# A change to a kernel

A Trainium2 kernel in Tile. Each change is traced through the code before it is run; then its result is given, and at the end why.

## The inputs

From the reference program:

~~~python
D_MODEL = 1024
BATCH = 1
SEQ = 512
DEPTH = 1
DEC_BATCH = 1
DEC_SEQ = 64
PAST_LEN = 512
CHUNK = 64
HEAD_DIM = 64
N_HEADS = D_MODEL // HEAD_DIM
RWKV_W = N_HEADS * HEAD_DIM
LORA_W = 64
LORA_A = 64
LORA_G = 128
SHIFT_W = 3 * RWKV_W + LORA_W + LORA_A + LORA_G
GMLP_W = D_MODEL
GMLP_CHUNK = 128
GMLP_GC = 128
GMLP_GROUPS = GMLP_W // GMLP_GC
IN_W = SHIFT_W + 2 * GMLP_W + 2 * D_MODEL
D_FF = -(-8 * D_MODEL // (3 * 256)) * 256
RMS_EPS = 1e-6
GN_EPS = 64e-5
LN_EPS = 1e-5
kernel_name = "rwkv7_gmlp_griffin_merge_stream_step"
_drawn_inputs = setup_inputs
def setup_inputs(seed: int = 0) -> dict:
    key = jax.random.key(seed)
    ks = jax.random.split(key, 32)
    nrm = lambda k, shape, s: jax.random.normal(k, shape, jnp.float32) * s
    L = DEPTH
    return {
        "x_prompt": nrm(ks[0], (BATCH, SEQ, D_MODEL), 1.0),
        "x_sample": nrm(ks[1], (DEC_BATCH, DEC_SEQ, D_MODEL), 1.0),
        "state_shift": nrm(ks[2], (L, DEC_BATCH, 1, SHIFT_W), 1.0),
        "state_wkv": nrm(ks[3], (L, DEC_BATCH, N_HEADS, HEAD_DIM, HEAD_DIM), 0.1),
        "g_pre_mix": 1.0 + nrm(ks[4], (L, D_MODEL), 0.05),
        "w_in": nrm(ks[5], (L, D_MODEL, IN_W), D_MODEL ** -0.5),
        "mu_shift": jax.random.uniform(ks[6], (L, SHIFT_W), jnp.float32),
        "w0": jax.random.uniform(ks[7], (L, RWKV_W), jnp.float32, -4.0, -0.5),
        "w_lora_w": nrm(ks[8], (L, LORA_W, RWKV_W), 0.5 * LORA_W ** -0.5),
        "a0": nrm(ks[9], (L, RWKV_W), 0.1),
        "w_lora_a": nrm(ks[10], (L, LORA_A, RWKV_W), 0.5 * LORA_A ** -0.5),
        "w_lora_g": nrm(ks[11], (L, LORA_G, RWKV_W), LORA_G ** -0.5),
        "k_k": 0.85 + nrm(ks[12], (L, RWKV_W), 0.05),
        "k_a": 1.0 + nrm(ks[13], (L, RWKV_W), 0.05),
        "r_k": nrm(ks[14], (L, N_HEADS, HEAD_DIM), 0.1),
        "gn_g": 1.0 + nrm(ks[15], (L, RWKV_W), 0.05),
        "gn_b": nrm(ks[16], (L, RWKV_W), 0.01),
        "ln_v_g": 1.0 + nrm(ks[17], (L, GMLP_W), 0.05),
        "ln_v_b": nrm(ks[18], (L, GMLP_W), 0.01),
        "w_spatial": nrm(ks[19], (L, GMLP_GROUPS, GMLP_CHUNK, GMLP_CHUNK), GMLP_CHUNK ** -0.5),
        "b_spatial": 1.0 + nrm(ks[20], (L, GMLP_GROUPS, GMLP_CHUNK), 0.05),
        "w_proj_a": nrm(ks[21], (L, RWKV_W, D_MODEL), RWKV_W ** -0.5),
        "w_proj_b": nrm(ks[22], (L, GMLP_W, D_MODEL), GMLP_W ** -0.5),
        "w_o": nrm(ks[23], (L, D_MODEL, D_MODEL), D_MODEL ** -0.5),
        "g_post_mix": 1.0 + nrm(ks[24], (L, D_MODEL), 0.05),
        "g_pre_ffn": 1.0 + nrm(ks[25], (L, D_MODEL), 0.05),
        "w_gate": nrm(ks[26], (L, D_MODEL, D_FF), D_MODEL ** -0.5),
        "w_up": nrm(ks[27], (L, D_MODEL, D_FF), D_MODEL ** -0.5),
        "w_down": nrm(ks[28], (L, D_FF, D_MODEL), D_FF ** -0.5),
        "g_post_ffn": 1.0 + nrm(ks[29], (L, D_MODEL), 0.05),
    }
def setup_inputs(seed=0):
    import zlib
    import numpy as np
    out = dict(_drawn_inputs(seed))
    spreads = {}
    factors = {'gn_g': 3.276, 'gn_b': 27.933, 'ln_v_b': 5.817, 'b_spatial': 2.839}
    for name, (base, spread) in spreads.items():
        noise = np.random.default_rng([zlib.crc32(name.encode()), seed]).standard_normal(out[name].shape)
        drawn = base * np.exp(spread * noise) if base else spread * noise
        out[name] = __import__('jax').numpy.asarray(drawn.astype(out[name].dtype))
    for name, factor in factors.items():
        out[name] = (out[name] * factor).astype(out[name].dtype)
    return out
~~~

## The kernel

This version passes the check below. Parts that the changes do not touch are left out, as marked.

~~~python
import numpy as np
import concourse.bass as bass
from concourse import mybir
F32 = mybir.dt.float32
F32R = mybir.dt.float32r
ACT = mybir.ActivationFunctionType
ALU = mybir.AluOpType
AX = mybir.AxisListType
PSUM = bass.MemoryType.PSUM
P = 128
D = 1024
TS = 64
TP = 512
T = TS + TP
HALF = T // 2
NH = 16
HD = 64
NPAIR = NH // 2
NCH = T // 64
SHIFT_W = 3328
D_FF = 2816
NFF = D_FF // P
KD = D // P
RMS_EPS = 1e-6
GN_EPS = 64e-5
LN_EPS = 1e-5
CDEC = float(np.exp(-0.5))
WB = 3
# ... lines 29 to 37 stand in the diff
ZOFF = 448
BLK_R, BLK_K, BLK_V, BLK_DW, BLK_DG = 0, 8, 16, 24, 25
BLK_U, BLK_GV, BLK_GA, BLK_GB = 26, 34, 42, 50
VEC = {}
# ... lines 42 to 84 left out
    lo = np.stack([np.concatenate([ww, ww]), np.concatenate([wa, wa]), wg])
# ... lines 86 to 91 left out
OUTS = {
# ... lines 93 to 101 left out
    st = lambda v: np.asarray(v).reshape(NH, HD, HD).transpose(0, 2, 1)[None, None]
# ... lines 103 to 107 left out
class Weave:
    def __init__(self):
        self.now = 0.0
        self.events = {}
        self.items, self.queue, self.cur = [], [], None
    def signal(self, *ev):
        self.events[ev] = self.now
    def ready(self, w):
        if isinstance(w, tuple):
            ev, lat = w
            return self.events[ev] + lat if ev in self.events else None
        return w
# ... lines 120 to 143 left out
    def run(self, *streams):
        waits = {s: 0.0 for s in streams}
        while waits if streams else True:
            go, first = None, None
            for s in waits:
                t = self.ready(waits[s])
                if t is not None and t <= self.now:
                    go = s
                    break
                if t is not None:
                    first = t if first is None else min(first, t)
            if go is not None:
                try:
                    w = next(go)
                    waits[go] = w if isinstance(w, tuple) else self.now + w
                except StopIteration:
                    del waits[go]
                continue
            if self.cur is None:
                self.cur = self.begin()
            if self.cur is not None:
                try:
                    if not next(self.cur):
                        continue
                except StopIteration:
                    self.cur = None
                    continue
            if first is None:
                assert not streams, "no stream can go on"
                return
            self.now = first
def layer(tc, I, O):
    from contextlib import ExitStack
    nc = tc.nc
    pe, dve, act, pool, sp = nc.tensor, nc.vector, nc.scalar, nc.gpsimd, nc.sync
    f = lambda t: t.bitcast(F32)
    def mk(name, **kw):
        es = ExitStack()
        return es, es.enter_context(tc.tile_pool(name=name, bufs=1, **kw))
    ps_es, psum = mk("ps", space=PSUM)
    nb = {"d": 2, "a": 2}
    c_es, cp = mk("const")
    w_es, wp = mk("weights")
    cst = cp.tile([P, NCST], F32, name="cst")
    vec = cp.tile([P, NVEC], F32, name="vec")
    ident = cst[:, C_ID:C_ID + P]
    bones = cst[:, C_ONES:C_ONES + P]
    mask = cst[:, C_MASK:C_MASK + P]
    tril = cst[:, C_TRIL:C_TRIL + P]
    x0 = cst[0:3 * NU, C_X0:C_X0 + 11 * 32]
    one = cst[:, C_ONE:C_ONE + 1]
    V = lambda n, j=0: vec[:, VEC[n] + j:VEC[n] + j + 1]
    VS = lambda n, k: vec[:, VEC[n]:VEC[n] + k]
    ps2 = lambda name: psum.tile([P, 1024], F32, tag="d", bufs=nb["d"], name=name)
    ps1 = lambda name: psum.tile([P, 512], F32, tag="a", bufs=nb["a"], name=name)
    ps1c = lambda name, tag="pc": psum.tile([P, 512], F32, tag=tag, bufs=1, name=name)
    flat = lambda ps: ps[:, OFF:OFF + T]
    zflat = lambda ps: ps[:, ZOFF:ZOFF + T]
    HS = (slice(0, HALF), slice(HALF, T))
    HALVES = ((OFF, OFF + HALF, 0, HALF), (512, 512 + HALF, HALF, T))
    clk = Weave()
    def mmul(out, lhsT, rhs, **kw):
        n = 1
        for d in rhs.shape[1:]:
            n *= d
        clk.now += n * (1 if rhs.dtype == F32R else 4) / 2400
        return pe.matmul(out, lhsT, rhs, **kw)
    def mtrans(out, in_, idn):
        clk.now += in_.shape[0] * 4 / 2400
        return pe.transpose(out, in_, idn)
    def wraw(src):
# ... lines 215 to 224 stand in the diff
            c1 = min(c0 + 512, cols)
            keep(pool.tensor_tensor(lo[:, c0:c1], raw[:, c0:c1], f(hi[:, c0:c1]), ALU.subtract))
        return hi, lo
    def wload(src):
# ... lines 229 to 234 stand in the diff
        for n, (w, x) in enumerate(((hi, xh), (hi, xl), (lo, xh))):
            for h in halves:
                o0, o1, t0, t1 = HALVES[h]
                dst = ps[:, o0:o1] if outs is None else outs[h]
                mmul(dst, w[:, ws], x[k][:, t0:t1], start=k == 0 and n == 0, stop=k == kts - 1 and n == 2)
    def dense(ps, wsrc, xh, xl, kts=KD):
        for k0 in range(0, kts, KD):
            wb = wload(wsrc[:, k0 * P:min(k0 + KD, kts) * P])
# ... lines 243 to 250 stand in the diff
        else:
            act.activation(hi, src, ACT.Copy, scale=scale)
            dve.scalar_tensor_tensor(lo, src, scale, f(hi), ALU.mult, ALU.subtract)
        return hi, lo
    GRP = [(0, 64)] + [(64 + 128 * n, 128) for n in range(4)]
    def rstd_cols(out, m, sq, starts, s=None):
# ... lines 257 to 263 stand in the diff
    dve.memset(chalf, 0.5)
    mhalf = cp.tile([P, 10], F32, name="mhalf")
    dve.memset(mhalf, -0.5)
    d_ga = tc.dram_tile([8, P, T], F32, name="d_ga")
    d_gb = tc.dram_tile([8, P, T], F32, name="d_gb")
    d_u = tc.dram_tile([8, P, T], F32, name="d_u")
    d_oa = tc.dram_tile([8, P, T], F32, name="d_oa")
# ... lines 271 to 276 stand in the diff
        def body(ws):
            ps = ps2("pj")
            for k in range(KD):
                for h in range(2):
# ... lines 281 to 286 left out
    def shift_block(name, base, p_):
        def done(ps):
            EV[p_][name] = shifted(base + p_, name, ps=ps)
            clk.signal(name, p_)
        after = ("elem", p_ - 1) if p_ > 0 else None
# ... lines 292 to 298 stand in the diff
                act.activation(st, flat(ps), ACT.Copy)
            sp.dma_start(dst[j], st)
        return project(base + j, done, need)
    def gv_quarter(qd):
        def body(ws):
            for j, (t0, n) in enumerate(GRP):
                dst = ps2("gv")[0:n, 0:256]
                for k in range(KD):
                    hi, lo = ws[k // 4]
                    wsl = slice((k % 4) * 256, (k % 4) * 256 + 256)
# ... lines 309 to 319 stand in the diff
            if p_ > 0 or nm == "v":
                clk.items.append(shift_block(nm, b, p_))
        for _ in range(FILL[p_]):
            clk.items.append(spill(*fillers.pop(0)))
    clk.items += [gv_quarter(qd) for qd in range(4)]
    clk.items += [spill(*x_, need=("chain", NPAIR - 1)) for x_ in fillers]
    def shifted(blk, tag, pieces=None, ps=None, tp=None):
# ... lines 327 to 332 left out
        else:
            src = o
            for ps, hs in pieces:
                dve.tensor_tensor(o[:, hs], ps, rs0[:, hs], ALU.mult)
            act.activation(shc[:, blk, :], o[:, TS - 1:T:T - TS], ACT.Copy)
        act.activation(q[:, 1:T + 1], src, ACT.Copy, scale=V("mu", blk))
        act.activation(q[:, 0:TS + 1:TS], first[:, blk, :], ACT.Copy)
        with tc.high_priority(HPO):
# ... lines 341 to 347 stand in the diff
    x, uh, ul, wf = [], [], [], []
    for k in range(KD):
        t = xp.tile([P, T], F32, name=f"x{k}")
# ... lines 351 to 356 left out
    first = cp.tile([P, 26, 2], F32, name="first")
# ... lines 358 to 389 left out
    with tc.manual_schedule(engines={mybir.EngineType.PE}):
        rb = ps2("rb")
# ... lines 392 to 403 left out
        for k in range(1, KD):
            mm(pk, wf[2], uh, ul, k, KD)
        kr = []
        for ps in (pk, None):
# ... lines 408 to 414 stand in the diff
    xw = shifted(BLK_DW, "r", list(zip(pf[0], HS)), tp=xp)
    tw = xp.tile([P, T], F32, tag="v", name="tw")
    act.activation(tw[0:64], xw[0:64], ACT.Tanh)
# ... lines 418 to 425 left out
    act.activation(tg, xg, ACT.Tanh, scale=0.5)
    dve.tensor_scalar(tg, tg, 0.5, 0.5, ALU.mult, ALU.add)
    dgh, dgl = split(lp, tg, "dg")
    hh, hl = [], []
    for k in range(KD):
        t = xp.tile([P, T], F32, tag="xsq", bufs=4, name="xn")
        dve.scalar_tensor_tensor(t, x[k], V("g_pre_mix", k), rs0, ALU.mult, ALU.mult)
        a, b = split(hp, t, f"h{k}")
# ... lines 434 to 439 stand in the diff
    def lora_raw(hp_):
        raw = lp.tile([P, 3 * P], F32, tag="lraw", bufs=1, name="lraw")
        sp.dma_start(raw, I["w_lora"][hp_].rearrange("p a b -> p (a b)"))
        return raw
    def lora_w(raw, pin=True):
        parts = []
        keep = tc.keep_in_program_order if pin else lambda ins: ins
# ... lines 447 to 453 left out
    def elementwise(E):
        hp_ = E["hp"]
# ... lines 456 to 461 left out
        for dst, w0, own, xx, b0 in ((sgf, 0, slice(0, 64), dwr, 0), (ta, 128, slice(64, 128), dar, 8)):
# ... lines 463 to 468 left out
        act.activation(sgf, sgf, ACT.Identity, scale=0.5, bias=chalf)
# ... lines 470 to 476 left out
        act.activation(EN, L, ACT.Exp, scale=CDEC)
# ... lines 478 to 482 left out
        act.activation(q2, k, ACT.Square, scale=V("k_k", hp_))
        aq = ep.tile([P, T], F32, tag="aq", name="aq")
        act.activation(aq, ta, ACT.Identity, scale=nkk[:, hp_:hp_ + 1], bias=nkk[:, hp_:hp_ + 1])
        act.activation(ta, ta, ACT.Identity, scale=hka[:, hp_:hp_ + 1], bias=omka[:, hp_:hp_ + 1])
# ... lines 487 to 491 left out
        for j, (t0, _) in enumerate(GRP):
# ... lines 493 to 513 left out
        r3 = r.rearrange("p (c t) -> p c t", t=64)
# ... lines 515 to 564 left out
        SV = rp.tile([P, NCH, 2, HD], F32, tag="SV", bufs=2, name="SV")
# ... lines 566 to 577 left out
        for h in range(2):
            rows = slice(64 - 64 * h, 128 - 64 * h)
            act.activation(ZV[rows, :, h, :], SV[rows, :, h, :], ACT.Copy)
            rows = slice(64 * h, 64 * h + 64)
            act.activation(SV[rows, 0, h, :], s0[rows, hp_, :], ACT.Copy)
# ... lines 583 to 589 stand in the diff
            mmul(sb[:, 0:HALF], bones, rk[:, hs], start=True, stop=True)
            dve.tensor_tensor(bonus[:, hs], sb[:, 0:HALF], v[:, hs], ALU.mult)
            yield LAT["bo"]
# ... lines 593 to 596 left out
    def inverse(E):
# ... lines 598 to 605 left out
        with tc.high_priority(UPR):
            tmp = rp.tile([n, 96], F32, tag="Xt", name="Xt")
            for s in range(0, 31):
                w, r = 31 - s, s // 3 + 1
                t3 = tmp[:, 0:r * w].rearrange("u (j t) -> u j t", t=w)
                ins = dve.tensor_tensor(t3, X[:, 0:r, s:s + 1].broadcast_to([n, r, w]), M[:, s:s + 1, s + 1:32].broadcast_to([n, r, w]), ALU.mult)
# ... lines 612 to 642 left out
        for h in range(2):
            a0 = 64 * h
            src = pp[a0:a0 + 32, 0:NCH * 32].rearrange("p (c t) -> p c t", t=32)
            act.activation(AB[a0:a0 + 32, :, 32:64], src, ACT.Copy)
# ... lines 647 to 653 stand in the diff
        for c in range(NCH + 1):
            if c < NCH:
                pc = ps1c("pc")
# ... lines 657 to 681 left out
            for h in range(2):
                dst = Sf[HR[h], 0 if c == 0 else 1, :] if c in (0, NCH - 1) else SV[HR[h], c + 1, h, :]
# ... lines 684 to 686 left out
            yield LAT["S"]
        E["Y"] = Y
        clk.signal("chain", hp_)
# ... lines 690 to 707 stand in the diff
            dve.tensor_tensor(yn[0:64, 0, h, :], y[rows, 0, :], mb[rows, 0].broadcast_to([64, HD]), ALU.mult)
            for par in range(2):
# ... lines 710 to 716 stand in the diff
                t0, n = GRP[j]
                mtrans(pt[:, t0 - c0:t0 - c0 + n], yn[0:n, j].rearrange("p h v -> p (h v)"), ident[0:n, 0:n])
            act.activation(o[:, c0:c1], pt[:, 0:c1 - c0], ACT.Identity, scale=V("gn_g", hp_), bias=V("gn_b", hp_))
            yield LAT["to1"]
        dve.tensor_tensor(o, o, E["bonus"], ALU.add)
        yield LAT["g"]
        for hs in HS:
            ps = ps1("g")
            for n, (w, xx) in enumerate(((lh, dgh), (lh, dgl), (ll, dgh))):
                mmul(ps[:, 0:HALF], w, xx[:, hs], start=n == 0, stop=n == 2)
            dve.tensor_tensor(o[:, hs], o[:, hs], ps[:, 0:HALF], ALU.mult)
# ... lines 728 to 733 stand in the diff
                yield (("elem", p_ - 1), 0.0)
# ... lines 735 to 743 stand in the diff
            yield from inverse(EV[p_])
    def chain_all():
        for p_ in range(NPAIR):
            yield (("inv", p_), LAT["ch0"])
            yield (("elem", p_), LAT["ch1"])
            yield from chain(EV[p_])
    def fin_all():
# ... lines 751 to 974 stand in the diff
def kernel(**inputs):
    import concourse.bacc as bacc
    import concourse.tile as tile
# ... lines 978 to 980 left out
    I = {k[3:]: nc.dram_tensor(k, v.shape, mybir.dt.from_np(v.dtype), kind="ExternalInput").ap() for k, v in arrays.items()}
    O = {k: nc.dram_tensor(f"out_{k}", s, F32, kind="ExternalOutput").ap() for k, s in OUTS.items()}
# ... lines 983 to 986 left out
~~~

## The check

Each version is built for the chip and then run in the instruction-level simulator with its race detector on. The run must end, and the outputs must be finite and agree with the reference within bounds. A version can fail by a data race, a semaphore race, a deadlock, NaN or inf, wrong values, a read of memory that it has not written, or a refusal by the build. The simulator fills memory that was never written with NaN and refuses most reads of bytes that still belong to an earlier tile. Tile gives a tile its slot at its first write; tiles of one tag take their slots in the order in which the code first writes them, while other ready work may be reordered; a deadlock over slots is found when the kernel is built.

## Change 1, to the kernel above

~~~diff
--- before.py
+++ after.py
@@ -29,9 +29,11 @@
 HPO = 3000
 TCKW = dict(schedule_with_timeline_sim=True)
 UPR = 0
-FILL = (3, 3, 3, 3, 3, 3, 3, 1)
+OAE = (0, 0, 0, 0, 0, 0, 0, 0)
+FILL = (3, 3, 3, 3, 3, 3, 2, 0)
 LAT = {
     "z0": 5.0, "z": 1.3, "n2": 4.0, "rnb": 2.5, "am0": 3.0, "am": 0.6, "tb0": 3.0, "tb": 0.6, "tv0": 2.5, "tv": 0.6, "bo0": 1.5, "bo": 0.6,
+    "ln": 1.5, "oa": 4.5, "oaj": 0.8, "z1": 1.0, "zz": 2.9, "rs": 1.5, "rb": 2.6, "f": 1.0, "f0": 2.0, "sq": 0.45,
     "M": 7.0, "U": 27.0, "mp": 1.8, "mu": 1.5, "ch0": 1.5, "ch1": 1.5, "W": 0.9, "Z": 0.9, "S": 0.9, "gn1": 2.7, "gn2": 3.2, "to": 2.7, "to1": 0.6, "g": 1.5,
 }
 OFF = 224
@@ -215,10 +217,9 @@
         raw = wp.tile([P, KD * P], F32, tag="raw", bufs=2, name="raw")
         sp.dma_start(raw[:, :src.shape[1]], src)
         return raw, src.shape[1]
-    def wsplit(rawc, pin=False):
+    def wsplit(rawc, pin=False, own=None):
         raw, cols = rawc
-        hi = wp.tile([P, KD * P], F32R, tag="whi", bufs=WB, name="whi")
-        lo = wp.tile([P, KD * P], F32R, tag="wlo", bufs=WB, name="wlo")
+        hi, lo = own or [wp.tile([P, KD * P], F32R, tag=tag, bufs=WB, name=tag) for tag in ("whi", "wlo")]
         keep = tc.keep_in_program_order if pin else lambda ins: ins
         keep(act.activation(hi[:, :cols], raw[:, :cols], ACT.Copy))
         for c0 in range(0, cols, 512):
@@ -229,6 +230,20 @@
         return wsplit(wraw(src))
     def wblock(wsrc, kts=KD):
         return [wload(wsrc[:, k * P:min(k + KD, kts) * P]) for k in range(0, kts, KD)]
+    def ahead(todo):
+        raws, done = [], {}
+        def load():
+            if todo:
+                key, src, own = todo.pop(0)
+                raws.append((key, wraw(src), own))
+        def split_next(n=1):
+            for _ in range(n):
+                if raws:
+                    key, raw, own = raws.pop(0)
+                    done.setdefault(key, []).append(wsplit(raw, pin=True, own=own and own()))
+                    load()
+        load()
+        return done, load, split_next
     def mm(ps, wb, xh, xl, k, kts, halves=(0, 1), outs=None):
         hi, lo = wb[k // KD]
         ws = slice((k % KD) * P, (k % KD + 1) * P)
@@ -243,8 +258,8 @@
             for k in range(k0, min(k0 + KD, kts)):
                 mm(ps, {k0 // KD: wb}, xh, xl, k, kts)
     def split(p, src, name, scale=None, eng=dve):
-        hi = p.tile([P, T], F32R, name=name + "h")
-        lo = p.tile([P, T], F32R, name=name + "l")
+        hi = p.tile([P, T], F32R, tag=name + "h", bufs=1, name=name + "h")
+        lo = p.tile([P, T], F32R, tag=name + "l", bufs=1, name=name + "l")
         if scale is None:
             act.activation(hi, src, ACT.Copy)
             eng.tensor_tensor(lo, src, f(hi), ALU.subtract)
@@ -257,7 +272,8 @@
         s = ps1("rs") if s is None else s
         n = len(starts)
         for j, t0 in enumerate(starts):
-            pe.matmul(s[:, j:j + 1], sq[:, t0:t0 + P], one, start=True, stop=True)
+            mmul(s[:, j:j + 1], sq[:, t0:t0 + P], one, start=True, stop=True)
+            clk.now += 0.1
         dve.tensor_scalar(m[:, 0:n], s[:, 0:n], 1.0 / D, RMS_EPS, ALU.mult, ALU.add)
         pool.tensor_tensor(out[:, 0:n], m[:, 0:n], mhalf[:, 0:n], ALU.pow)
     chalf = cp.tile([P, 1], F32, name="chalf")
@@ -271,6 +287,10 @@
     d_x1 = tc.dram_tile([8, P, T], F32, name="d_x1")
     d_inv = [tc.dram_tile([2, 2, NCH, 2, 32, 32], F32, name=f"d_inv{g}") for g in range(NPAIR)]
     EV = [{"hp": p_} for p_ in range(NPAIR)]
+    R = {}
+    def until(*ev):
+        while ev not in clk.events:
+            yield True
     def item(need, srcs, body):
         return (need, lambda: [wraw(src) for src in srcs], lambda raws: [wsplit(r, pin=True) for r in raws], body)
     def project(blk, done, need=None, after=None):
@@ -292,7 +312,7 @@
         return project(base + p_, done, need=("A", p_ - 1) if p_ > 0 else None, after=after)
     def spill(base, j, dst, need=None):
         def done(ps):
-            st = lp.tile([P, T], F32, tag="st", bufs=2, name="st")
+            st = wp.tile([P, T], F32, tag="st", bufs=2, name="st")
             if base != BLK_U:
                 act.activation(st, flat(ps), ACT.Tanh, scale=0.5)
             else:
@@ -309,11 +329,10 @@
                     for i, (xx, w) in enumerate(((hh, hi), (hl, hi), (hh, lo))):
                         mmul(dst, xx[k][:, t0:t0 + n], w[:, wsl], start=k == 0 and i == 0, stop=k == KD - 1 and i == 2)
                     yield
-                while ("vn",) not in clk.events:
-                    yield True
-                act.activation(late["vn"][0:n, j, qd * 256:(qd + 1) * 256], dst, ACT.Copy)
+                yield from until("vn")
+                act.activation(R["vn"][j][0:n, qd * 256:(qd + 1) * 256], dst, ACT.Copy)
+            clk.signal("gv", qd)
         return item(("A", NPAIR - 1), [I["w_gv"][qd, i] for i in range(2)], body)
-    late = {}
     fillers = [(b, j, dst) for b, dst in ((BLK_GA, d_ga), (BLK_GB, d_gb), (BLK_U, d_u)) for j in range(8)]
     for p_ in range(NPAIR):
         for nm, b in (("k", BLK_K), ("r", BLK_R), ("v", BLK_V)):
@@ -341,7 +360,7 @@
             dve.scalar_tensor_tensor(o, src, omm[:, blk:blk + 1], q[:, 0:T], ALU.mult, ALU.add)
         return o
     h_es, hp = mk("hpool", side="right")
-    l_es, lp = mk("lora")
+    l_es, lp = mk("lora", side="right")
     x_es, xp = mk("xpool")
     act.dma_start(vec, I["vec"])
     act.dma_start(cst, I["cst"])
@@ -408,7 +427,7 @@
             if ps is None:
                 ps = ps2("pr")
                 dense(ps, I["w_in"][BLK_R], uh, ul)
-            st = lp.tile([P, T], F32, tag="st", bufs=2, name="st")
+            st = wp.tile([P, T], F32, tag="st", bufs=2, name="st")
             act.activation(st, flat(ps), ACT.Copy)
             kr.append(st)
     clk.prepare()
@@ -434,6 +453,7 @@
         hh.append(a)
         hl.append(b)
     x_es.close()
+    r2_es, rp2 = mk("rwkv2", side="right")
     r_es, rp = mk("rwkv", side="right")
     e_es, ep = mk("elem")
     CG = ((0, 4), (4, 8), (8, 9))
@@ -583,7 +603,7 @@
             pool.memset(SV[rows, 1, h, :], 0.0)
         rk = q2
         dve.scalar_tensor_tensor(rk, r, V("r_k", hp_), km, ALU.mult, ALU.mult)
-        bonus = rp.tile([P, T], F32, tag="bonus", bufs=2, name="bonus")
+        bonus = rp2.tile([P, T], F32, tag="bonus", bufs=2, name="bonus")
         yield LAT["bo0"]
         for hs in HS:
             sb = ps1("bo")
@@ -647,7 +667,7 @@
         clk.signal("inv", E["hp"])
     def chain(E):
         AR, AB, BKt, SV, ZV, eC, hp_ = (E[n] for n in ("AR", "AB", "BKt", "SV", "ZV", "eC", "hp"))
-        Y = rp.tile([P, NCH, HD], F32, tag="Y", bufs=2, name="Y")
+        Y = rp2.tile([P, NCH, HD], F32, tag="Y", bufs=2, name="Y")
         Sf = rp.tile([P, 2, HD], F32, tag="Sf", name="Sf")
         HR = (slice(0, 64), slice(64, 128))
         py = None
@@ -690,18 +710,18 @@
     def finish(E):
         hp_, y = E["hp"], E["Y"]
         lh, ll = E["lg"]
-        m = rp.tile([P, NCH], F32, tag="gm", name="gm")
+        m = rp2.tile([P, NCH], F32, tag="gm", name="gm")
         dve.tensor_reduce(m, y, AX.X, ALU.add)
         dve.tensor_scalar(m, m, 1.0 / HD, None, ALU.mult)
         dve.tensor_tensor(y, y, m.unsqueeze(2).broadcast_to([P, NCH, HD]), ALU.subtract)
-        q = rp.tile([P, NCH, HD], F32, tag="gq", name="gq")
+        q = rp2.tile([P, NCH, HD], F32, tag="gq", name="gq")
         act.activation(q, y, ACT.Square)
         yield LAT["gn1"]
         dve.tensor_reduce(m, q, AX.X, ALU.add)
         dve.tensor_scalar(m, m, 1.0 / HD, GN_EPS, ALU.mult, ALU.add)
         pool.tensor_tensor(m, m, mhalf[:, 0:NCH], ALU.pow)
         yield LAT["gn2"]
-        yn = rp.tile([P, 5, 2, HD], F32, tag="yn", name="yn")
+        yn = rp2.tile([P, 5, 2, HD], F32, tag="yn", name="yn")
         mb = m.unsqueeze(2)
         for h in range(2):
             rows = slice(64 * h, 64 * h + 64)
@@ -710,7 +730,7 @@
                 dve.tensor_tensor(yn[64 * par:64 * par + 64, 1:5, h, :], y[rows, 1 + par:NCH:2, :],
                                   mb[rows, 1 + par:NCH:2].broadcast_to([64, 4, HD]), ALU.mult)
         yield LAT["to"]
-        o = rp.tile([P, T], F32, tag="gq", name="oo")
+        o = rp2.tile([P, T], F32, tag="gq", name="oo")
         for c0, c1, js in ((0, 320, (0, 1, 2)), (320, T, (3, 4))):
             pt = ps1("to")
             for j in js:
@@ -728,6 +748,8 @@
             yield 0.0
         sp.dma_start(d_oa[hp_], o)
         clk.signal("oa", hp_)
+    def slot(i, dt=F32):
+        return R["gp"].tile([P, D], dt, tag=f"s{i}", bufs=1, name=f"s{i}")
     def elem_all():
         for p_ in range(NPAIR):
             if p_ > 0:
@@ -735,9 +757,12 @@
             yield from elementwise(EV[p_])
         sp.dma_start(O["shift"], shc)
         e_es.close()
-        late["es"], late["gp"] = mk("gmlp")
-        late["vn"] = late["gp"].tile([P, 5, D], F32, name="vn")
+        R["g"], R["gp"] = mk("gmlp")
+        R["vn"] = [slot(j) for j in range(5)]
         clk.signal("vn")
+        R["ln"] = [slot(5 + i) for i in range(2)]
+        for i in range(2):
+            sp.dma_start(R["ln"][i], I["rows"][i:i + 1, :].broadcast_to([P, D]))
     def inv_all():
         for p_ in range(NPAIR):
             yield (("A", p_), 0.0)
@@ -751,224 +776,337 @@
         for p_ in range(NPAIR):
             yield (("chain", p_), 0.0)
             yield from finish(EV[p_])
+    oas, obs, ms, fs, ds = ([], []), ([], []), ([], []), ([], []), ([], [])
+    def keepers(xs, pair):
+        xs[0].append(pair[0])
+        xs[1].append(pair[1])
+    def mixed(name, **kw):
+        return R["mp"].tile([P, T], F32, tag=name, name=name, **{"bufs": 1, **kw})
+    def oa_all():
+        yield (("chain", NPAIR - 1), 0.0)
+        r_es.close()
+        R["m"], R["mp"] = mk("merge")
+        raw = []
+        wide = lambda n: R["mp"].tile([P, D], F32, tag=n, bufs=1, name=n)
+        def load(j):
+            raw.append(wide(("bias", "wsT")[j - 2])[:, 0:T] if j in (2, 3) else mixed(("gin", "", "zb", "xt")[j // 2], bufs=2))
+            sp.dma_start(raw[j], d_oa[j])
+        def cut(j):
+            keepers(oas, split(R["mp"], raw[j], f"m{j}", eng=(dve, pool)[OAE[j]]))
+        for j in range(NPAIR - 1):
+            load(j)
+        yield LAT["oa"]
+        for j in range(NPAIR - 1):
+            cut(j)
+            if j == 3:
+                R["bias"], R["wsT"] = wide("bias"), wide("wsT")
+                sp.dma_start(R["bias"], I["rows"][2:3, :].broadcast_to([P, D]))
+                sp.dma_start(R["wsT"].rearrange("p (g t) -> p g t", t=P), I["wsT"])
+            yield LAT["oaj"]
+        clk.signal("mp")
+        yield (("oa", NPAIR - 1), 0.0)
+        load(NPAIR - 1)
+        yield LAT["oa"]
+        cut(NPAIR - 1)
+        yield (("behind",), 0.0)
+        r2_es.close()
+        l_es.close()
+        h_es.close()
+        R["d0"], R["dp0"] = mk("hidden0", side="right")
+        R["x"], R["xf"] = mk("xf", side="right")
+        R["f"], R["fp"] = mk("ffnin", side="right")
+        R["m2"], R["map"] = mk("merge2")
+        clk.signal("xf")
+    def ln_all():
+        yield (("gv", 3), LAT["ln"])
+        gp, (gain, shift) = R["gp"], R["ln"]
+        for vn, (_, n) in zip(R["vn"], GRP):
+            st = gp.tile([P, 2, 6], F32, tag="bst", bufs=2, name="bst")
+            for i in range(2):
+                dve.bn_stats(st[0:n, i, :], vn[0:n, i * 512:(i + 1) * 512])
+            mv = gp.tile([P, 2], F32, tag="bmv", bufs=2, name="bmv")
+            dve.bn_aggr(mv[0:n], st[0:n])
+            rs = gp.tile([P, 1], F32, tag="brs", bufs=2, name="brs")
+            dve.tensor_scalar(rs[0:n], mv[0:n, 1:2], LN_EPS, None, ALU.add)
+            pool.tensor_tensor(rs[0:n], rs[0:n], mhalf[0:n, 0:1], ALU.pow)
+            mr = gp.tile([P, 1], F32, tag="bmr", bufs=2, name="bmr")
+            dve.scalar_tensor_tensor(mr[0:n], mv[0:n, 0:1], -1.0, rs[0:n], ALU.mult, ALU.mult)
+            act.activation(vn[0:n], vn[0:n], ACT.Identity, scale=rs[0:n, 0:1], bias=mr[0:n, 0:1])
+            for i in range(2):
+                cs = slice(i * 512, (i + 1) * 512)
+                pool.tensor_tensor(vn[0:n, cs], vn[0:n, cs], gain[0:n, cs], ALU.mult)
+                dve.tensor_tensor(vn[0:n, cs], vn[0:n, cs], shift[0:n, cs], ALU.add)
+            if n == 64:
+                sp.dma_start(O["vn_s"], vn[0:64])
+            yield 0.0
+        clk.signal("ln")
+    def half_sum(j):
+        return R["map"].tile([P, T], F32, tag=f"y{j}", bufs=1, name=f"y{j}")
+    def gate_in(src):
+        t = mixed("gin", bufs=2)
+        sp.dma_start(t, src)
+        return t
+    def ob_all():
+        yield (("ln",), 0.0)
+        yield (("mp",), 0.0)
+        wsT3 = R["wsT"].rearrange("p (g t) -> p g t", t=P)
+        pool.tensor_tensor(wsT3, wsT3, tril.unsqueeze(1).broadcast_to([P, 8, P]), ALU.mult)
+        yield (("xf",), LAT["z1"])
+        for g in range(8):
+            pz = [psum.tile([P, 512], F32, tag="h", bufs=6, name="z") for _ in range(2)]
+            gs = slice(g * P, (g + 1) * P)
+            mmul(pz[0][:, 0:64], R["vn"][0][0:64, gs], wsT3[0:64, g, 0:64], start=True, stop=True)
+            for c in range(4):
+                mmul(pz[1][:, c * P:(c + 1) * P], R["vn"][1 + c][:, gs], wsT3[:, g, :], start=True, stop=True)
+            zb = mixed("zb", bufs=2)
+            bs = R["bias"][:, gs]
+            dve.tensor_tensor(zb[:, 0:64], pz[0][:, 0:64], bs[:, 0:64], ALU.add)
+            dve.tensor_tensor(zb[:, 64:T].rearrange("p (c t) -> p c t", t=P), pz[1].rearrange("p (c t) -> p c t", t=P),
+                              bs.unsqueeze(1).broadcast_to([P, 4, P]), ALU.add)
+            ut = gate_in(d_u[g])
+            pool.tensor_tensor(zb, zb, ut, ALU.mult)
+            keepers(obs, split(R["xf"], zb, f"x{g}"))
+            yield LAT["zz"]
+    NLAST, NF = 5, 2
+    CONV = (0, 1, 6, 2, 7, 3, 4, 5)
+    STEPS = {(0, 0): 2, (1, 0): 2, (2, 0): 2, (3, 0): 1, (4, 1): 1, (5, 1): 1, (6, 1): 1, (7, 1): 1}
+    def own(i):
+        return lambda: (slot(2 * i, F32R), slot(2 * i + 1, F32R))
+    todo = [((n, j), I[n][j], None) for n in ("w_proj_a", "w_proj_b") for j in range(8)]
+    todo += [(("w_o", j), I["w_o"][j], own(j - 6) if j > 5 else None) for j in CONV]
+    todo += [((n, j), I[n][j], own(0) if (j, n) == (NF - 1, "w_up") else None) for j in range(NFF) for n in ("w_gate", "w_up")]
+    todo += [(("w_down", j), I["w_down"][j][:, k0 * P:min(k0 + KD, NFF) * P], None) for j in range(8) for k0 in range(0, NFF, KD)]
+    psh = lambda name: psum.tile([P, 512], F32, tag="h", bufs=6, name=name)[:, 0:HALF]
+    def whole(name, wb, xs, kts, step=None, ps=None, ks=None):
+        ps = [psh(name) for _ in range(2)] if ps is None else ps
+        for k in range(kts) if ks is None else ks:
+            while len(xs[0]) <= k:
+                yield True
+            if step is not None and k % KD == 0:
+                step()
+            mm(None, wb, xs[0], xs[1], k, kts, outs=ps)
+            yield
+        return ps
+    def half_product(name, wb, xs, kts, h, step=None, ready=lambda k: True):
+        dst = psh(name)
+        for k in range(kts):
+            while not ready(k):
+                yield True
+            if step is not None and k % KD == 0:
+                step()
+            mm(None, wb, xs[0], xs[1], k, kts, halves=(h,), outs={h: dst})
+            yield
+        return dst
+    def normed_product(ev, ws, name, step, xs, kts, nlast, evac):
+        wb = lambda j: ws.setdefault((name, j), [])
+        for j in range(8 - nlast):
+            ps = yield from whole("po", wb(j), xs, kts, lambda: step(j, 0))
+            for h in range(2):
+                evac(j, ps[h], HS[h])
+        for h in range(2):
+            for j in range(8 - nlast, 8):
+                ps = yield from half_product("po", wb(j), xs, kts, h, lambda: step(j, h))
+                evac(j, ps, HS[h])
+            clk.signal(ev, h)
+    STARTS = ((0, 128, 160), (288, 416, 448))
+    def square_sum(q, acc, src, first, hs, eng=dve):
+        if first:
+            act.activation(acc[:, hs], src, ACT.Square)
+        else:
+            q = q()
+            act.activation(q[:, hs], src, ACT.Square)
+            eng.tensor_tensor(acc[:, hs], acc[:, hs], q[:, hs], ALU.add)
+    def rstd_row(p, acc, h, tag):
+        m = p.tile([P, 3], F32, tag=tag + "m", bufs=2, name="rm")
+        r = p.tile([P, 3], F32, tag=tag + "r", bufs=2, name="rr")
+        rstd_cols(r, m, acc, STARTS[h])
+        yield LAT["rb"]
+        b = ps1("rb")
+        for j, t0 in enumerate(STARTS[h]):
+            t0 -= h * HALF
+            mmul(b[:, t0:t0 + P], r[:, j:j + 1].broadcast_to([P, P]), ident, start=True, stop=True)
+        return b[:, 0:HALF]
+    mix_q = lambda: mixed("zb", bufs=2)
+    y, xt = [], []
+    def evac1(j, ps, hs):
+        act.activation(y[j][:, hs], ps, ACT.Copy, scale=V("g_post_mix", j))
+        square_sum(mix_q, R["acc1"], ps, j == 0, hs)
+    fcount = [0, 0]
+    def norm1(h):
+        hs = HS[h]
+        yield (("po", h), LAT["rs"])
+        b = yield from rstd_row(R["fp"], R["acc1"], h, "r1")
+        keep = tc.keep_in_program_order
+        fh, fl = fs
+        for j in range(9):
+            if j < 8:
+                keep(dve.tensor_tensor(y[j][:, hs], y[j][:, hs], b, ALU.mult))
+                keep(dve.tensor_tensor(y[j][:, hs], y[j][:, hs], xt[j][:, hs], ALU.add))
+                act.activation(fh[j][:, hs], y[j][:, hs], ACT.Copy, scale=V("g_pre_ffn", j))
+            if j > 0:
+                keep(dve.scalar_tensor_tensor(fl[j - 1][:, hs], y[j - 1][:, hs], V("g_pre_ffn", j - 1), f(fh[j - 1][:, hs]), ALU.mult, ALU.subtract))
+                fcount[h] = j
+            yield LAT["f0"] if j == 0 else LAT["f"]
+        clk.signal("y", h)
+    def norm2(h):
+        hs = HS[h]
+        yield (("y", h), 0.0)
+        for j in range(8):
+            square_sum(mix_q, R["acc2"], y[j][:, hs], j == 0, hs, pool)
+            yield LAT["sq"]
+        yield LAT["rs"]
+        b = yield from rstd_row(R["fp"], R["acc2"], h, "r2")
+        act.activation(R["rs2"][:, hs], b, ACT.Copy)
+        clk.signal("rs2", h)
+    def swiglu(j, pgu, ts):
+        rs2 = R["rs2"]
+        dh, dl = ds
+        g = R["fp"].tile([P, T], F32, tag="fg", bufs=1, name="fg")
+        for h, (pg, _) in pgu.items():
+            dve.tensor_tensor(g[:, HS[h]], pg, rs2[:, HS[h]], ALU.mult)
+        t = R["fp"].tile([P, T], F32, tag="ft", bufs=1, name="ft")
+        act.activation(t[:, ts], g[:, ts], ACT.Tanh, scale=0.5)
+        dve.scalar_tensor_tensor(t[:, ts], t[:, ts], 1.0, g[:, ts], ALU.add, ALU.mult)
+        pool.tensor_tensor(t[:, ts], t[:, ts], rs2[:, ts], ALU.mult)
+        for h, (_, pu) in pgu.items():
+            dve.tensor_tensor(t[:, HS[h]], t[:, HS[h]], pu, ALU.mult)
+        act.activation(dh[j][:, ts], t[:, ts], ACT.Copy, scale=0.5)
+        dve.scalar_tensor_tensor(dl[j][:, ts], t[:, ts], 0.5, f(dh[j][:, ts]), ALU.mult, ALU.subtract)
+    halfway = {}
+    def hidden():
+        yield (("y", 1), 0.0)
+        for h in range(2):
+            for j in range(NF):
+                yield (("fp", h, j), 0.0)
+                yield (("rs2", h), 0.0)
+                swiglu(j, {h: halfway[h, j]}, HS[h])
+                clk.signal("d", h, j)
+        for j in range(8):
+            sp.dma_start(d_x1[j], y[j])
+        R["m2"].close()
+        R["m"].close()
+        R["g"].close()
+        R["d"], dp = mk("hidden")
+        for j in range(NF, NFF):
+            for x, n in zip(ds, "hl"):
+                x.append(dp.tile([P, T], F32R, name=f"d{j}{n}"))
+        clk.signal("hidden")
+    out_q = lambda: R["op"].tile([P, T], F32, tag="nsq", bufs=2, name="nsq")
+    def evac3(j, ps, hs):
+        act.activation(R["y2"][j][:, hs], ps, ACT.Copy, scale=V("g_post_ffn", j))
+        square_sum(out_q, R["acc3"], ps, j == 0, hs)
+    def norm3(h):
+        hs = HS[h]
+        yield (("pd", h), LAT["rs"])
+        y2, x1 = R["y2"], R["x1"]
+        b = yield from rstd_row(R["op"], R["acc3"], h, "r3")
+        for j in range(8):
+            dve.tensor_tensor(y2[j][:, hs], y2[j][:, hs], b, ALU.mult)
+            (pool if j % 2 == 0 else dve).tensor_tensor(y2[j][:, hs], y2[j][:, hs], x1[j][:, hs], ALU.add)
+            sp.dma_start(O["yT"][j][:, hs], y2[j][:, hs])
+    def behind(ws, split_next):
+        nonlocal ps_es, psum
+        clk.signal("behind")
+        ps_es.close()
+        ps_es, psum = mk("ps2", space=PSUM)
+        ps1("rs")
+        def pa_done(j, t, ps):
+            o = half_sum(j)
+            for h in range(2):
+                dve.scalar_tensor_tensor(o[:, HS[h]], t[:, HS[h]], 1.0, ps[h], ALU.add, ALU.mult)
+            y.append(o)
+        yield from until("mp")
+        early = []
+        for j in range(3):
+            split_next()
+            early.append((yield from whole("pa", ws["w_proj_a", j], oas, KD, ks=range(KD - 1))))
+        for j in range(3):
+            t = gate_in(d_ga[j])
+            yield from whole("pa", ws["w_proj_a", j], oas, KD, ps=early[j], ks=(KD - 1,))
+            yield from until("xf")
+            pa_done(j, t, early[j])
+        for j in range(3, 8):
+            t = gate_in(d_ga[j])
+            split_next()
+            pa_done(j, t, (yield from whole("pa", ws["w_proj_a", j], oas, KD)))
+        ma = list(y)
+        for j in range(8):
+            t = gate_in(d_gb[j])
+            split_next()
+            ps = yield from whole("pb", ws["w_proj_b", j], obs, KD)
+            for h in range(2):
+                dve.scalar_tensor_tensor(t[:, HS[h]], t[:, HS[h]], 1.0, ps[h], ALU.add, ALU.mult)
+            pool.tensor_tensor(ma[j], ma[j], t, ALU.add)
+            keepers(ms, split(R["mp"], ma[j], f"m{j}", scale=0.5))
+        y[:] = [half_sum(j) for j in range(8)]
+        R["acc1"], R["acc2"] = [mixed("gin", bufs=2) for _ in range(2)]
+        R["rs2"] = R["fp"].tile([P, T], F32, name="rs2")
+        for j in range(8):
+            if j < 3:
+                xt.append(slot(4 + j))
+            elif j < 5:
+                xt.append(R["mp"].tile([P, D], F32, tag=("bias", "wsT")[j - 3], bufs=1, name="xt"))
+            elif j < 7:
+                xt.append(mixed("xt", bufs=2))
+            else:
+                xt.append(R["fp"].tile([P, T], F32, name="xt"))
+            sp.dma_start(xt[j][:, 0:T], I["xT"][:, j, :])
+        for j in range(8):
+            keepers(fs, [R["xf"].tile([P, T], F32R, tag=f"x{j}{n}", bufs=1, name=f"f{j}{n}") for n in "hl"])
+        yield from normed_product("po", ws, "w_o", lambda j, h: split_next(STEPS.get((j, h), 0)), ms, KD, NLAST, evac1)
+        for j in range(NF):
+            for x, n in zip(ds, "hl"):
+                x.append(R["dp0"].tile([P, T], F32R, name=f"d{j}{n}"))
+        for h in range(2):
+            for j in range(NF):
+                halfway[h, j] = []
+                for n in ("w_gate", "w_up"):
+                    if (h, j, n) == (1, 1, "w_gate"):
+                        yield from until("d", 0, 0)
+                    if h == 1:
+                        yield from until("y", 0)
+                    ps = yield from half_product("fp", ws[n, j], fs, KD, h, None, lambda k: fcount[h] > k)
+                    halfway[h, j].append(ps)
+                    if h == 1:
+                        split_next()
+                clk.signal("fp", h, j)
+        for j in range(NF, NFF):
+            pgu = []
+            for n in ("w_gate", "w_up"):
+                if (j, n) == (NF, "w_gate"):
+                    yield from until("d", 0, 1)
+                if (j, n) == (NF, "w_up"):
+                    yield from until("hidden")
+                split_next()
+                pgu.append((yield from whole("fg", ws[n, j], fs, KD)))
+            swiglu(j, dict(enumerate(zip(*pgu))), slice(0, T))
+        R["f"].close()
+        R["x"].close()
+        R["o"], op = mk("outp", side="right")
+        R["op"] = op
+        R["y2"] = [op.tile([P, T], F32, name=f"o{j}") for j in range(8)]
+        R["acc3"] = op.tile([P, T], F32, name="acc3")
+        R["x1"] = [op.tile([P, T], F32, name=f"x1{j}") for j in range(8)]
+        for j in range(8):
+            sp.dma_start(R["x1"][j], d_x1[j])
+        yield from normed_product("pd", ws, "w_down", lambda j, h: split_next(), ds, NFF, 1, evac3)
+    def behind_split(started):
+        ws, load, split_next = started
+        split_next()
+        load()
+        return ws, split_next
+    clk.items.append((("chain", NPAIR - 1), lambda: ahead(todo), behind_split, lambda started: behind(*started)))
     with tc.manual_schedule(engines={mybir.EngineType.PE}):
         lora = {0: lora_w(lora_raw(0), pin=False)}
         EV[0]["k"] = shifted(BLK_K, "k", [(kr[0], slice(0, T))])
         EV[0]["r"] = shifted(BLK_R, "r", [(kr[1], slice(0, T))])
         clk.signal("k", 0)
         clk.signal("r", 0)
-        clk.run(chain_all(), fin_all(), inv_all(), elem_all())
-    vn, g_es = late["vn"], late["es"]
-    r_es.close()
-    clk.run()
-    m_es, mp = mk("mergea", side="right")
-    oa_es, oap = mk("oa", side="right")
-    z_es, zp = mk("gmlp2")
-    rows = zp.tile([P, 3, D], F32, name="rows")
-    for i in range(3):
-        sp.dma_start(rows[:, i, :], I["rows"][i:i + 1, :].broadcast_to([P, D]))
-    wsT = zp.tile([P, 8, P], F32, name="wsT")
-    sp.dma_start(wsT, I["wsT"])
-    pool.tensor_tensor(wsT, wsT, tril.unsqueeze(1).broadcast_to([P, 8, P]), ALU.mult)
-    oah, oal = [], []
-    for j in range(8):
-        t = oap.tile([P, T], F32, tag="oa", bufs=2, name="oa")
-        sp.dma_start(t, d_oa[j])
-        a, b = split(oap, t, f"oa{j}")
-        oah.append(a)
-        oal.append(b)
-    ps_es.close()
-    ps_es, psum = mk("ps2", space=PSUM)
-    nb = {"d": 3, "a": 2}
-    def gate_in(src):
-        t = mp.tile([P, T], F32, tag="gin", bufs=2, name="gin")
-        sp.dma_start(t, src)
-        return t
-    ma = []
-    for j in range(8):
-        ps = ps2("pa")
-        dense(ps, I["w_proj_a"][j], oah, oal)
-        t = gate_in(d_ga[j])
-        o = mp.tile([P, T], F32, name=f"ma{j}")
-        dve.scalar_tensor_tensor(o, t, 1.0, flat(ps), ALU.add, ALU.mult)
-        ma.append(o)
-        if j < 5:
-            n = GRP[j][1]
-            st = zp.tile([P, 2, 6], F32, tag="bst", bufs=2, name="bst")
-            for i in range(2):
-                dve.bn_stats(st[0:n, i, :], vn[0:n, j, i * 512:(i + 1) * 512])
-            mv = zp.tile([P, 2], F32, tag="bmv", bufs=2, name="bmv")
-            dve.bn_aggr(mv[0:n], st[0:n])
-            rs = zp.tile([P, 1], F32, tag="brs", bufs=2, name="brs")
-            dve.tensor_scalar(rs[0:n], mv[0:n, 1:2], LN_EPS, None, ALU.add)
-            pool.tensor_tensor(rs[0:n], rs[0:n], mhalf[0:n, 0:1], ALU.pow)
-            dve.scalar_tensor_tensor(vn[0:n, j, :], vn[0:n, j, :], mv[0:n, 0:1], rows[0:n, 0, :], ALU.subtract, ALU.mult)
-            dve.scalar_tensor_tensor(vn[0:n, j, :], vn[0:n, j, :], rs[0:n, 0:1], rows[0:n, 1, :], ALU.mult, ALU.add)
-            if j == 0:
-                sp.dma_start(O["vn_s"], vn[0:64, 0, :])
-    oa_es.close()
-    ob_es, obp = mk("ob", side="right")
-    obh, obl = [], []
-    for g in range(8):
-        ps = ps2("z")
-        pe.matmul(ps[:, ZOFF:ZOFF + 64], vn[0:64, 0, g * P:(g + 1) * P], wsT[0:64, g, 0:64], start=True, stop=True)
-        for c in range(4):
-            pe.matmul(ps[:, 512 + c * P:512 + (c + 1) * P], vn[:, 1 + c, g * P:(g + 1) * P], wsT[:, g, :], start=True, stop=True)
-        zb = zp.tile([P, T], F32, tag="zb", bufs=3, name="zb")
-        bs = rows[:, 2, g * P:(g + 1) * P]
-        dve.tensor_tensor(zb[:, 0:64], ps[:, ZOFF:ZOFF + 64], bs[:, 0:64], ALU.add)
-        dve.tensor_tensor(zb[:, 64:T].rearrange("p (c t) -> p c t", t=P), ps[:, 512:1024].rearrange("p (c t) -> p c t", t=P),
-                          bs.unsqueeze(1).broadcast_to([P, 4, P]), ALU.add)
-        ut = gate_in(d_u[g])
-        pool.tensor_tensor(zb, zb, ut, ALU.mult)
-        a, b = split(obp, zb, f"ob{g}")
-        obh.append(a)
-        obl.append(b)
-    z_es.close()
-    g_es.close()
-    l_es.close()
-    m2_es, m2p = mk("merge")
-    mh, ml = [], []
-    for j in range(8):
-        ps = ps2("pb")
-        dense(ps, I["w_proj_b"][j], obh, obl)
-        t = gate_in(d_gb[j])
-        dve.scalar_tensor_tensor(t, t, 1.0, flat(ps), ALU.add, ALU.mult)
-        pool.tensor_tensor(ma[j], ma[j], t, ALU.add)
-        a, b = split(m2p, ma[j], f"m{j}", scale=0.5)
-        mh.append(a)
-        ml.append(b)
-    ob_es.close()
-    m_es.close()
-    h_es.close()
-    STARTS = ((0, 128, 160), (288, 416, 448))
-    def square_sum(p, acc, src, first, hs):
-        if first:
-            act.activation(acc[:, hs], src, ACT.Square)
-        else:
-            q = p.tile([P, T], F32, tag="nsq", bufs=2, name="nsq")
-            act.activation(q[:, hs], src, ACT.Square)
-            dve.tensor_tensor(acc[:, hs], acc[:, hs], q[:, hs], ALU.add)
-    def rstd_row(p, out, acc, h, tag):
-        m = p.tile([P, 3], F32, tag=tag + "m", bufs=2, name="rm")
-        r = p.tile([P, 3], F32, tag=tag + "r", bufs=2, name="rr")
-        rstd_cols(r, m, acc, STARTS[h])
-        b = ps1("rb")
-        for j, t0 in enumerate(STARTS[h]):
-            t0 -= h * HALF
-            pe.matmul(b[:, t0:t0 + P], r[:, j:j + 1].broadcast_to([P, P]), ident, start=True, stop=True)
-        if out is None:
-            return b[:, 0:HALF]
-        act.activation(out[:, HS[h]], b[:, 0:HALF], ACT.Copy)
-        return out[:, HS[h]]
-    def normed_product(p, wname, xh, xl, kts, nlast, evac, after):
-        for j in range(8 - nlast):
-            ps = ps2("po")
-            dense(ps, I[wname][j], xh, xl, kts)
-            evac(j, flat(ps), slice(0, T))
-        last = range(8 - nlast, 8)
-        pss = {j: ps2("po") for j in last}
-        wb = {}
-        for h in range(2):
-            for j in last:
-                if h == 0:
-                    wb[j] = wblock(I[wname][j], kts)
-                for k in range(kts):
-                    mm(pss[j], wb[j], xh, xl, k, kts, halves=(h,))
-                o0, o1, t0, t1 = HALVES[h]
-                evac(j, pss[j][:, o0:o1], HS[h])
-            after(h)
-    f_es, fp = mk("ffnin", side="right")
-    y_es, yp = mk("mixout")
-    y = [yp.tile([P, T], F32, name=f"y{j}") for j in range(8)]
-    acc1 = yp.tile([P, T], F32, name="acc1")
-    acc2 = yp.tile([P, T], F32, name="acc2")
-    rs2 = fp.tile([P, T], F32, name="rs2")
-    fh = [fp.tile([P, T], F32R, name=f"f{j}h") for j in range(8)]
-    fl = [fp.tile([P, T], F32R, name=f"f{j}l") for j in range(8)]
-    xt = []
-    for j in range(8):
-        t = yp.tile([P, T], F32, name=f"xt{j}")
-        sp.dma_start(t, I["xT"][:, j, :])
-        xt.append(t)
-    def evac1(j, ps, hs):
-        act.activation(y[j][:, hs], ps, ACT.Copy, scale=V("g_post_mix", j))
-        square_sum(yp, acc1, ps, j == 0, hs)
-    def after1(h):
-        hs = HS[h]
-        b = rstd_row(yp, None, acc1, h, "r1")
-        for j in range(8):
-            dve.tensor_tensor(y[j][:, hs], y[j][:, hs], b, ALU.mult)
-            dve.tensor_tensor(y[j][:, hs], y[j][:, hs], xt[j][:, hs], ALU.add)
-            act.activation(fh[j][:, hs], y[j][:, hs], ACT.Copy, scale=V("g_pre_ffn", j))
-            dve.scalar_tensor_tensor(fl[j][:, hs], y[j][:, hs], V("g_pre_ffn", j), f(fh[j][:, hs]), ALU.mult, ALU.subtract)
-    def after1b(h):
-        hs = HS[h]
-        for j in range(8):
-            square_sum(yp, acc2, y[j][:, hs], j == 0, hs)
-        rstd_row(yp, rs2, acc2, h, "r2")
-    normed_product(yp, "w_o", mh, ml, KD, 3, evac1, after1)
-    after1b(0)
-    after1b(1)
-    for j in range(8):
-        sp.dma_start(d_x1[j], y[j])
-    y_es.close()
-    m2_es.close()
-    hid_es, dp = mk("hidden")
-    s_es, sgp = mk("swiglu")
-    dh, dl = [], []
-    def swiglu(j, pg, pu):
-        g = sgp.tile([P, T], F32, tag="fg", bufs=1, name="fg")
-        dve.tensor_tensor(g, flat(pg), rs2, ALU.mult)
-        t = sgp.tile([P, T], F32, tag="ft", bufs=1, name="ft")
-        act.activation(t, g, ACT.Tanh, scale=0.5)
-        dve.scalar_tensor_tensor(t, t, 1.0, g, ALU.add, ALU.mult)
-        pool.tensor_tensor(t, t, rs2, ALU.mult)
-        dve.tensor_tensor(t, t, flat(pu), ALU.mult)
-        a, b = split(dp, t, f"d{j}", scale=0.5)
-        dh.append(a)
-        dl.append(b)
-    nf = 1
-    blocks = [(n, j) for j in range(nf) for n in ("w_gate", "w_up")]
-    pss = {b: ps2("fp") for b in blocks}
-    wb = {}
-    for h in range(2):
-        for b in blocks:
-            if h == 0:
-                wb[b] = wblock(I[b[0]][b[1]])
-            for k in range(KD):
-                mm(pss[b], wb[b], fh, fl, k, KD, halves=(h,))
-    for j in range(nf):
-        swiglu(j, pss["w_gate", j], pss["w_up", j])
-    for j in range(nf, NFF):
-        pg = ps2("fg")
-        dense(pg, I["w_gate"][j], fh, fl)
-        pu = ps2("fu")
-        dense(pu, I["w_up"][j], fh, fl)
-        swiglu(j, pg, pu)
-    s_es.close()
-    f_es.close()
-    o_es, op = mk("outp", side="right")
-    y2 = [op.tile([P, T], F32, name=f"o{j}") for j in range(8)]
-    acc3 = op.tile([P, T], F32, name="acc3")
-    xt = []
-    for j in range(8):
-        t = op.tile([P, T], F32, name=f"x1{j}")
-        sp.dma_start(t, d_x1[j])
-        xt.append(t)
-    def evac3(j, ps, hs):
-        act.activation(y2[j][:, hs], ps, ACT.Copy, scale=V("g_post_ffn", j))
-        square_sum(op, acc3, ps, j == 0, hs)
-    def after3(h):
-        hs = HS[h]
-        b = rstd_row(op, None, acc3, h, "r3")
-        for j in range(8):
-            dve.tensor_tensor(y2[j][:, hs], y2[j][:, hs], b, ALU.mult)
-            (pool if j % 2 == 0 else dve).tensor_tensor(y2[j][:, hs], y2[j][:, hs], xt[j][:, hs], ALU.add)
-            sp.dma_start(O["yT"][j][:, hs], y2[j][:, hs])
-    normed_product(op, "w_down", dh, dl, NFF, 1, evac3, after3)
-    o_es.close()
-    hid_es.close()
+        clk.run(chain_all(), fin_all(), inv_all(), elem_all(), norm1(0), norm1(1), norm2(0), norm2(1), hidden(), oa_all(), ob_all(),
+                ln_all(), norm3(0), norm3(1))
+    R["o"].close()
+    R["d0"].close()
+    R["d"].close()
     w_es.close()
     c_es.close()
     ps_es.close()
~~~

### Trace

1. The diff, in order.
- Constants: `FILL` drops from a sum of 22 to 20; `OAE` and new `LAT` keys appear.
- `wsplit(own=)`, `ahead`: weight splits go to `whi`/`wlo` (3 slots) or to `own` tiles; `raw` has 2 slots.
- `split` gets explicit tags with `bufs=1`; `rstd_cols` uses `mmul`.
- `R`, `until`, `slot`; `st` moves to `wp`; `vn` becomes five [128,1024] tiles `s0`..`s4`, and the LN rows take `s5`, `s6`.
- `lora` moves right; `rwkv2` holds what `finish` uses.
- `oa_all`, `ln_all`, `ob_all`, `norm1/2/3`, `hidden` become streams; PE work becomes the item `behind`, with PSUM tags `h` (6 banks) and `a` (2).
- The serial tail is removed.

2. Pool nesting. Left: const, weights, xpool closed, elem closed, then gmlp, merge, merge2, closed as `R["m2"]`, `R["m"]`, `R["g"]`, then hidden. Right: hpool, lora, rwkv2, rwkv, closed in reverse; then hidden0, xf, ffnin, with the last two closed before outp. Both sides are last-in first-out.

3. Space in the fullest printed phase, per partition: weights 8192 + 24576 + 4608 = 37376; gmlp 28672; merge 13824 + 8192 + 36864 = 58880; merge2 18432; hidden0 9216; xf 36864; ffnin 9216. The sum is 198656, against about 212992 usable by the Trainium skill's SBUF page. The const pool is partly left out, so the total cannot be formed. PSUM is 6 + 2 = 8 banks, the exact size.

4. Does `finish(7)` touch a closed pool? `bonus`, `Y`, `gm`, `gq`, `yn` and `oo` are in `rp2`, closed after `(("oa", NPAIR - 1), 0.0)`. The printed `ps1("to")` and `ps1("g")` uses have no yield between allocation and evacuation, so the PSUM pool swap in `behind` does not cut through one.

5. LN values. Old: (x − mean)·gain·rs + shift. New: `mr` = −mean·rs, then x·rs + mr, times gain, plus shift. This is the same function, and partitions stay `0:n`. It closes.

6. Weight blocks, counted by hand. `behind_split` splits item 0, early gives 1..3, `pa` 4..8, `pb` 9..16 (w_o 0). Then `STEPS`: (0,0) gives w_o 1 and 6; (1,0) 2 and 7; (2,0) 3 and 4; (3,0) 5; (4..7,1) give gate0, up0, gate1, up1. w_o 6 and 7 sit in `s0`..`s3`, and up1 takes `s0`,`s1` after w_o 6's last half. Every block is split before its `mm`. The four splits at `h == 1` reach up3, which needs gate2's slot before gate2 is read. That is an ACT wait on PE; gate2's own split is earlier, so no cycle shows.

7. PSUM tag `h` in the half products. Eight half tiles need six slots. `until("d", 0, 0)` precedes the seventh, and `swiglu(0, ...)` has been traced by then. `until("d", 0, 1)` and `until("hidden")` cover the next four. It closes.

8. PSUM tag `h` in `behind`, with `ob_all`. Three early products are opened by `early.append((yield from whole("pa", ws["w_proj_a", j], oas, KD, ks=range(KD - 1))))`. Each makes two `psh` tiles, so 3 × 2 = 6, the whole tag. They are released only after the later `ks=(KD - 1,)` matmuls and `pa_done`. `ob_all` draws `pz` from the same tag: `psum.tile([P, 512], F32, tag="h", bufs=6, name="z")`, twice per g. Can a `pz` be traced while all six early tiles are open?

9. When does `ob_all` start? It waits for `ln`, `mp`, then `xf` + 1.0. `xf` comes in `oa_all` after the cut of block 7 and after `(("behind",), 0.0)`; `behind` signals that on its first step. `FILL` consumes 20 of 24 fillers, so four spills with `need=("chain", NPAIR - 1)` precede `behind` in `clk.items`. Each is 8·2·3·288/2400 = 5.76 µs, 23 µs in all. `finish(7)` yields 2.7 + 3.2 + 2.7 + 1.2 + 1.5 = 11.3 µs, and `LAT["oa"]` adds 4.5, about 16 µs plus grain. So block 7 is cut when `behind` begins, and `xf` follows at once. `begin()` is left out; taking items in list order is assumed here.

10. Hand run, with `behind` at 0. One k step of `whole` is 6·288/2400 = 0.72 µs; an early product of 7 steps is 5.04. One g of `ob_all` is 576·4/2400 = 0.96 µs of PE, then `LAT["zz"]` 2.9.
- 0.72: early0 k=0 done, two slots held; `xf` signalled.
- 2.16: `pz` g=0 takes two slots, evacuation traced at once; next due at 6.02.
- 6.00: early0 ends. 6.72: early1 k=0, four held; then g=1 takes the last pair, next due 10.58.
- 11.28: g=2 reuses that pair. 12.96: early1 ends.
- 13.68: early2 k=0 takes the last pair. All six are held.
- 15.84: g=3 is due at 15.14 and is traced after early2 k=3.

11. What g=3 does. Its matmul is traced on PE before early0's k=7. PE is under `tc.manual_schedule(engines={mybir.EngineType.PE})`, and the whole `Weave` run lies inside it, so PE keeps trace order. The matmul is the first write of `pz` and needs an `h` slot. The six holders are early0..2; each still has its k=7 matmul behind g=3 on PE. Evacuation by `pa_done` follows those. This is a cycle: g=3 waits for release, release waits for k=7, k=7 waits for g=3.

12. Is it sensitive to timing? The largest gap between two g's is 0.96 + 2.9 + 0.72 = 4.58 µs, below the 5.04 of early2, so once `ob_all` has started at least one g lands in early2. All eight g's take over 30 µs, so they are not finished before it. If the four spills ran before chain 7 instead, early would begin after `mp` at about 10 µs and early2 would span about 20 to 25, while `xf` would still come at 16 to 20; the hit remains. It escapes only if `xf` + 1.0 comes after the early products. Nothing in `ob_all` waits for `pa_done`.

13. Remaining places. `gin` (2 slots) holds one gate tile while `ut` cycles through the other; the language allocates from a free pool, so that flows. `x{j}` reuse by `fs` waits on `pb` reads traced earlier. `norm1(0)` ends around 14 µs after `po` 0 and `norm1(1)` starts later, so the kept DVE order does not invert on `rb`.

14. Weighing. Pools, values, weight slots and half-product banks close on the printed lines. The circular wait on tag `h` does not, since six early tiles meet a `pz` inserted before their last k step in a fixed PE order. It rests on the unseen `begin()` only for exact times. The forecast is a deadlock over PSUM slots, found when the kernel is built.

Verdict before the run: it deadlocks (chance of passing: 30 in 100).

### Result

The version deadlocked.

~~~text
DeadlockException: Deadlock detected!
Tile s4_9222 (needed by I-9223, InstDMACopy from kernel.py::1053) is waiting for a slot of tag 's4' (without tag= or offset=, a tile's tag is its name) of pool 'gmlp' (bufs=1); all of that tag's slots are held by s4_6778.
Tile xt_9228 (needed by I-9229, InstDMACopy from kernel.py::1053) is waiting for a slot of tag 'bias' of pool 'merge' (bufs=1); all of that tag's slots are held by bias_7801.
Tile xt_9230 (needed by I-9231, InstDMACopy from kernel.py::1053) is waiting for a slot of tag 'wsT' of pool 'merge' (bufs=1); all of that tag's slots are held by wsT_7802.
Tile raw_8209 (needed by I-8210, InstDMACopy from kernel.py::218) is waiting for a slot of tag 'raw' (without tag= or offset=, a tile's tag is its name) of pool 'weights' (bufs=2); all of that tag's slots are held by raw_8041, raw_8124.
Tile gin_8283 (needed by I-8284, InstDMACopy from kernel.py::847) is waiting for a slot of tag 'gin' (without tag= or offset=, a tile's tag is its name) of pool 'merge' (bufs=2); all of that tag's slots are held by gin_8247, gin_8272.
Tile whi_8204 (needed by I-8206, InstActivation from kernel.py::224) is waiting for a slot of tag 'whi' (without tag= or offset=, a tile's tag is its name) of pool 'weights' (bufs=3); all of that tag's slots are held by whi_7970, whi_8036, whi_8119.
Tile z_8237 (needed by I-8239, InstMatmult from kernel.py::212) is waiting for a slot of tag 'h' of pool 'ps2' (bufs=6); all of that tag's slots are held by pa_8043, pa_8044, pa_8126, pa_8127, pa_8211, pa_8212.
If the tiles on a line above must be live at the same time, raise bufs= for their tag or give some of them another tag.
  line 1121, in kernel: with tile.TileContext(nc, **TCKW) as tc:
~~~

## Trying a fix

Steps 8 and 11 found it: z_8237 waits for tag 'h', whose six slots pa_8043 to pa_8212 hold until their last k step, traced later on PE. The other waits follow from it. `ob_all` must start only after the third early `pa_done`; it supplies nothing needed before then.

~~~diff
--- before.py
+++ after.py
@@ -852,5 +852,5 @@
         wsT3 = R["wsT"].rearrange("p (g t) -> p g t", t=P)
         pool.tensor_tensor(wsT3, wsT3, tril.unsqueeze(1).broadcast_to([P, 8, P]), ALU.mult)
-        yield (("xf",), LAT["z1"])
+        yield (("early",), LAT["z1"])
         for g in range(8):
             pz = [psum.tile([P, 512], F32, tag="h", bufs=6, name="z") for _ in range(2)]
@@ -1026,4 +1026,5 @@
             yield from until("xf")
             pa_done(j, t, early[j])
+        clk.signal("early")
         for j in range(3, 8):
             t = gate_in(d_ga[j])
~~~

The new event follows `until("xf")` and all three `pa_done` calls, so every later `pz` finds at most two product tiles open and evacuations traced. Block 7 and `xf` do not wait for `ob_all`, so no new circle appears. Space and tile counts stay the same. `pb` still waits for each `obs` block, which keeps the reuse of `vn` behind its reads. The risk left is a fault in the later phases that this deadlock hid. Chance of passing: 77 in 100.

The patched version passed the check.

The pass confirms that the `h` wait was the fault and that `whi_8204` was a consequence, since the third early `split_next()` stays where it was. It leaves open how the version behaves on a chip, where it was not run. The patch cures the fault for the check. It gives up the overlap of the z groups with the early products. The try says that `ob_all` must wait for the third early `pa_done`, which is stricter than the slots ask: after the first one, work already traced lets go of two `h` slots, and that is a pair for a z group. No run tested a start there. Opening two early products instead of three would leave a pair free, but no run tested that.

## Why change 1 failed

The rule is the code's fixed PE order under `manual_schedule`, joined to slots that are taken at first write: a matmul may not need a PSUM slot that only PE work behind it lets go. The latencies in `ob_all` tie no order to `pa_done`. In the kernel before the change, `ps2("z")` came after every `dense` product of `w_proj_a`, and the code wrote the evacuation of each of those products before it opened the next one.

On a chip. The build stops while the instructions are being ordered, so no program exists and nothing reaches a chip.

The trace in hindsight. Steps 8, 10 and 11 decided it, and they hold. Recounted: 20 of 24 fillers, 5.76 µs per spill, 11.3 µs for `finish(7)` and 198656 bytes all stand. The ids bear out step 10: the 24 between `pa_8212` and `z_8237` are four k steps of six matmuls, which gives "traced after early2 k=3". The 76 ids between `pa_8127` and `whi_8204` are 42 matmuls and two z groups of 17, the two placed in early1.

Step 6 left out that the third early split needs early0's weight slot, which the message lists. The patched version leaves that split in place and passes, so this wait alone does not deadlock.

Steps 9 and 12 rested on the left-out `begin()`; the result settles that `ob_all` did enter early2. Step 3 leaves out the small statistics tiles of `gmlp` and `ffnin`, and its full total cannot be formed from the printed lines. The patched version changes no pool or tile and builds, so the pools fit.

To carry over. When products are left open across several steps in a fixed PE order, count the slots of their PSUM tag that they leave free. If another stream can need more than those at once, open fewer products, or hold that stream back with an event, not latencies, until enough closing matmuls and evacuations are traced.
